# A change to a kernel

A Trainium2 kernel in raw Bass. Each change is traced through the code before it is run; then its result is given, and at the end why.

## The inputs

From the reference program:

~~~python
D_MODEL = 1024
BATCH = 1
SEQ = 512
DEPTH = 2
RW_HEADS = 8
RW_HEAD_DIM = 64
RW_WIDTH = RW_HEADS * RW_HEAD_DIM
RW_DECAY_RANK = 64
RW_ICLR_RANK = 64
RW_GATE_RANK = 128
RW_COLS = 3 * RW_WIDTH + RW_DECAY_RANK + RW_ICLR_RANK + RW_GATE_RANK
RW_GN_EPS = 64e-5
RET_HEADS = 4
RET_QK_DIM = 64
RET_V_DIM = 128
RET_QK_WIDTH = RET_HEADS * RET_QK_DIM
RET_V_WIDTH = RET_HEADS * RET_V_DIM
RET_COLS = 2 * RET_QK_WIDTH + 2 * RET_V_WIDTH
RET_CHUNK = 128
ROPE_BASE = 10000.0
SG_GROUPS = 4
SG_CHUNK = 128
SG_WIDTH = 512
SG_GROUP_DIM = SG_WIDTH // SG_GROUPS
SG_COLS = 2 * SG_WIDTH
N_BRANCH = 3
BRANCH_WIDTH = 512
GATE_COLS = N_BRANCH * D_MODEL
IN_COLS = RW_COLS + RET_COLS + SG_COLS + GATE_COLS
D_FF = 2816
CONV_WIDTH = 3
EPS = 1e-6
DEPTH_2 = 1
MEM_LEN = 256
HEAD_DIM = 64
CONV_CH = D_MODEL // 4
ATTN_HEADS = (3 * D_MODEL // 4) // HEAD_DIM
ATTN_WIDTH = ATTN_HEADS * HEAD_DIM
MIX_WIDTH = CONV_CH + ATTN_WIDTH
IN_WIDTH = 2 * CONV_CH + 3 * ATTN_WIDTH
MEM_HEADS = 4
def setup_inputs(seed=0):
    out = dict(first_inputs(seed))
    for name, value in second_inputs(seed + 1).items():
        if name != "x":
            out[name + "_2"] = value
    return out
def setup_inputs(seed=0):
    import zlib
    import numpy as np
    out = dict(_drawn_inputs(seed))
    spreads = {}
    factors = {'rw_w_up': 8.0,
     'rw_a0': 2.961,
     'rw_k_k': 3.79,
     'rw_k_a': 2.928,
     'rw_lnx_g': 2.936,
     'sg_ln_g': 3.261,
     'sg_ln_b': 5.347,
     'conv_ln_g_2': 3.464,
     'conv_ln_b_2': 4.935,
     'conv_out_g_2': 4.209,
     'xattn_norm_g_2': 8.0,
     'mem_norm_g_2': 8.0,
     'b_group_2': 26.408,
     'b_router_2': 58.08,
     'final_norm_g_2': 7.918,
     'moe_norm_g_2': 8.0}
    for name, (base, spread) in spreads.items():
        noise = np.random.default_rng([zlib.crc32(name.encode()), seed]).standard_normal(out[name].shape)
        drawn = base * np.exp(spread * noise) if base else spread * noise
        out[name] = __import__('jax').numpy.asarray(drawn.astype(out[name].dtype))
    for name, factor in factors.items():
        out[name] = (out[name] * factor).astype(out[name].dtype)
    return out
~~~

## The kernel

This version passes the check below. Parts that the changes do not touch are left out, as marked.

~~~python
from contextlib import ExitStack
import numpy as np
import concourse.bass as bass
from concourse import mybir
F32 = mybir.dt.float32
F32R = mybir.dt.float32r
ALU = mybir.AluOpType
ACT = mybir.ActivationFunctionType
AX = mybir.AxisListType
P = 128
D = 1024
S = 512
KD = D // P
DEPTH = 2
RW_W = 512
RW_T = 14
PAIRS = RW_W // P
C = 64
NCH = S // C
LEVELS = 5
# ... lines 21 to 64 left out
def flat(ap):
    return ap.rearrange("p a b -> p (a b)")
# ... lines 67 to 70 left out
def next_high(nc, T, act, t):
    act.wait_ge(T.sems["next"]["w_full"][0], 16)
    raw = T.w[:, 0, 0:KD * 256].rearrange("p (k c) -> p k c", k=KD)[:, :, t * P:t * P + P]
    nc.scalar.copy(T.next_hi[:, t, :, :], raw).then_inc(T.sems["next"]["w_hi"], 1)
# ... lines 75 to 87 left out
def sem_set(nc, ctx, prefix, names):
    named, every = {}, []
    for n in names.split():
        n, _, k = n.partition("*")
        made = [ctx.enter_context(nc.semaphore(f"{prefix}_{n}{i if k else ''}")) for i in range(int(k or 1))]
# ... lines 93 to 99 left out
FRONT_CHUNKS = 17
FRONT_SEMS = ("w_full*2 w_hi w_lo done half took*2 clock mean_ready "
# ... lines 102 to 107 left out
class FrontWork:
    def __init__(self, nc, T, homes):
        def at(home, skip, name, *shape, dt=F32):
            return over(nc, home + skip * 1024, "front_" + name, *shape, dt=dt)
        y_sg, y_rw, p, alpha, runs, beta, bonus, spare = homes
# ... lines 113 to 138 left out
def front_phase(nc, T, f, stale, weights, layer, R, homes, y_ret, y_sg):
    p, nxt = R.p, T.sems["next"]
    jobs, half = 2 * FRONT_CHUNKS, KD // 2
    col = lambda name, j: T.lc[:, LCOLS[name][0] + j:LCOLS[name][0] + j + 1]
    B = FrontWork(nc, T, homes)
# ... lines 144 to 148 left out
    with ExitStack() as ctx:
        def part(name, *shape, dt=F32):
            return ctx.enter_context(nc.sbuf_tensor(f"front_{name}_{layer}", [P, *shape], dt))
# ... lines 152 to 170 left out
        def _(sync):
# ... lines 172 to 174 left out
            sync.dma_start(R.masks[:, :, :], T.dram["rmask"]).then_inc(f["masks_loaded"], 16)
            sync.dma_start(B.wsT[:, :], T.dram["sg_wT"][ds(layer, 1)].rearrange("l p c -> p (l c)")).then_inc(
                f["sg_loaded"], 16)
            sync.dma_start(B.causal[:, :], T.dram["causal"]).then_inc(f["sg_loaded"], 16)
            sync.dma_start(B.rows[:, :, :].rearrange("p a b -> p (a b)"),
                           T.dram["sg_rows"][ds(layer, 1), 0:2 * S].to_broadcast([P, 2 * S])).then_inc(
                               f["sg_loaded"], 16)
            for c in range(2, FRONT_CHUNKS):
# ... lines 183 to 189 left out
                if c == 10:
                    sync.wait_ge(f["ret_done"], RET_HEADS)
                    sync.dma_start(B.up[:, :], R.up()[:, 0, :]).then_inc(f["prep_loaded"], 16)
# ... lines 193 to 197 left out
        def _(pool):
            def low(n):
# ... lines 200 to 202 left out
                nc.gpsimd.tensor_tensor(split(w_lo, c, t), raw(c, t), split(w_hi, c, t).bitcast(F32),
                                        ALU.subtract).then_inc(f["w_lo"], 1)
# ... lines 205 to 228 left out
        def _(pe):
            def tokens_job(n):
# ... lines 231 to 238 left out
                for m in range(4):
# ... lines 240 to 249 left out
                    if t == 1 and m == 1:
                        mm.then_inc(f["half"], 1)
# ... lines 252 to 319 left out
            def sum_kk(j):
                if j:
                    pe.wait_ge(f["guarded"], j)
                else:
                    pe.wait_ge(f["decay_ready"], PAIRS)
                    pe.wait_ge(f["rate_ready"], PAIRS)
# ... lines 326 to 355 left out
        def _(act):
            def high(n):
# ... lines 358 to 362 left out
                nc.scalar.copy(split(w_hi, c, t), raw(c, t)).then_inc(f["w_hi"], 1)
            def high_h(ks):
                for k in ks:
                    act.wait_ge(f["h_scaled"], k + 1)
                    nc.scalar.copy(B.early_hi[:, k, :], B.scaled(k)).then_inc(f["early_hi"], 1)
            def keep_high_h(ks):
                act.wait_ge(f["done"], Z_JOBS)
                for k in ks:
                    act.wait_ge(f["early_hi"], k + 1)
                    nc.scalar.copy(T.h_hi[:, k, :], B.early_hi[:, k, :].bitcast(F32)).then_inc(f["copied_hi"], 1)
            def take_tokens(n, b):
                c = n // 2
                dst, x = (vt, 2 * b), c - 2
                if c >= 7:
                    dst, x = (v, 2 * b), c - 7
# ... lines 378 to 445 left out
            def take_rk(j):
# ... lines 447 to 449 left out
                nc.scalar.copy(R.bonus[:, j, :], T.ps[7][:, :]).then_inc(f["rk_taken"], 1)
            rsqrt(act, f["r_rooted"], 0, B.r[:, :], T.ps[6][:, :], 1.0 / D, T.eps(EPS))
            for n in range(jobs):
# ... lines 453 to 455 left out
                if token_chunk(c) and t == 1:
                    act.wait_ge(f["half"], TOKEN_CHUNKS.index(c) + 1)
# ... lines 458 to 490 left out
        def _(dve):
# ... lines 492 to 570 left out
            def betas(j):
                kk, beta = R.alpha[:, j, :], R.beta[:, j, :]
# ... lines 573 to 578 left out
            def bonus(j):
# ... lines 580 to 595 left out
            def low_h():
                for k in range(KD):
                    dve.wait_ge(f["early_hi"], k + 1)
                    nc.vector.tensor_tensor(B.early_lo(k), B.scaled(k), B.early_hi[:, k, :].bitcast(F32),
                                            ALU.subtract).then_inc(f["early_lo"], 1)
# ... lines 601 to 610 left out
            for out, first, count in ((one_less_ka, "k_a", 4), (one_less_mu, "mu", 12)):
                columns = T.lc[:, LCOLS[first][0]:LCOLS[first][0] + count]
# ... lines 613 to 625 left out
            link(nc.vector.memset(R.runs[:, :, :, 0:1], 1.0))
# ... lines 627 to 644 left out
            bonus(0)
            betas(1)
            bonus(1)
            guard(3)
            betas(2)
            bonus(2)
            betas(3)
            bonus(3)
            bias_group(2)
            bias_group(3)
            gate_group(2)
            gate_group(3)
def rwkv_chunk_phases(nc, T, pre, rec, R, home, fetch_first):
    U = 2 * PAIRS
    heads = (slice(0, C), slice(C, 2 * C))
    def sb(kb, name, *shape):
        return over(nc, home + kb * 1024, "rec_" + name, *shape)
    def own_buffers(X, units):
        X.LT, X.X, X.XT, X.T1, X.BT0, X.BT1 = (units(n) for n in "LT X XT T1 BT0 BT1".split())
        X.AkT, X.bT, X.kT, X.vT, X.AbrT, X.AkrT = (units(n) for n in "AkT bT kT vT AbrT AkrT".split())
        X.BT = X.BT0, X.BT1
        return X
    spare = iter(range(12))
    weights = T.w.rearrange("p s c -> p (s c)")
    def in_weights(_):
        i = next(spare)
        return weights[:, i * S:i * S + S].rearrange("p (u c) -> p u c", u=U)
    own = iter((86, 88, 90, 92, 94, 96, 98, 100, 102, 116, 118, 120))
    sets = (own_buffers(Named(), lambda n: sb(next(own), n, U, C)), own_buffers(Named(), in_weights))
    M, Rs, Un = sb(122, "M", PAIRS, C), sb(123, "Rs", PAIRS, C), sb(124, "Un", PAIRS, C)
    rmask = R.masks
    def mask(n):
        return rmask[:, n, :].unsqueeze(1).to_broadcast([P, U, C])
    ident = mask(LEVELS + 4)
    def units(bank):
# ... lines 680 to 685 stand in the diff
        with nc.Block() as block:
            @block.sync
            def _(sync):
                if c == 0:
                    fetch_first(sync)
                    clear(sync, rec["stale"])
                else:
# ... lines 693 to 708 stand in the diff
                    nc.gpsimd.memset(M[:, :, :], 0.0)
# ... lines 710 to 716 stand in the diff
                                                ALU.mult).then_inc(pre[s]["bt_ready"], 1)
# ... lines 718 to 804 stand in the diff
        def of_set(t, s):
            return flat(t[:, 2 * s:2 * s + 2, :])
        with nc.Block() as block:
            @block.sync
            def _(sync):
                for s in range(2):
                    clear(sync, pre[s])
            @block.tensor
            def _(pe):
                for n in range(4):
                    now = chunk_tokens(4 * c + n)
                    def add(kind, lhs, rhs, start, stop, which=(0, 1)):
                        for i in range(2):
                            for s in which:
                                for h in range(2):
                                    q = token_half(s, h) if kind in (RIGHT, SOLVED) else heads[h]
                                    mm = nc.tensor.matmul(region(kind, s)[q, i * C:i * C + C], lhs(s, i, h),
                                                          rhs(s, i, h), start=start and i == 0, stop=stop and i == 1)
                        return mm
                    own = lambda a, b: (lambda s, i, h: (a, b)[s][token_half(s, h), 2 * n + i, :])
                    by_token = lambda t: (lambda s, i, h: t[token_half(s, h), 2 * s + i, :])
                    state = lambda s, i, h: M[heads[h], 2 * s + i, :]
                    features = lambda t: (lambda s, i, h: t[heads[h], 2 * s + i, now])
                    A, B = sets
                    values = own(A.vT, B.vT)
                    add(RIGHT, own(A.AkT, B.AkT), values, True, False).then_inc(rec["part_done"], 1)
                    if n:
                        pe.wait_ge(rec["state_ready"], n)
                    pe.wait_ge(rec["part_done"], 3 * n + 1)
                    add(RIGHT, features(R.alpha), state, False, True).then_inc(rec["right_done"], 1)
                    add(CHANGE, own(A.kT, B.kT), values, True, False)
                    if n:
                        pe.wait_ge(rec["y_taken"], 2 * n)
                    add(Y, values, own(A.AkrT, B.AkrT), True, False).then_inc(rec["part_done"], 1)
                    for s in range(2):
                        pe.wait_ge((rec["right_taken"], rec["right_taken_dve"])[s], n + 1)
                        add(SOLVED, own(A.XT, B.XT), by_token(Rs), True, True, (s,)).then_inc(rec["u_done"], 1)
                    pe.wait_ge(rec["part_done"], 3 * n + 2)
                    add(Y, state, features(R.rho), False, False).then_inc(rec["part_done"], 1)
                    pe.wait_ge(rec["u_taken"], n + 1)
                    pe.wait_ge(rec["u_taken_dve"], n + 1)
                    add(CHANGE, own(A.bT, B.bT), by_token(Un), False, True).then_inc(rec["change_done"], 1)
                    pe.wait_ge(rec["part_done"], 3 * n + 3)
                    add(Y, by_token(Un), own(A.AbrT, B.AbrT), False, True).then_inc(rec["y_done"], 1)
            @block.scalar
            def _(act):
                for n in range(4):
                    act.wait_ge(rec["right_done"], n + 1)
                    nc.scalar.copy(of_set(Rs, 0), region(RIGHT, 0)).then_inc(rec["right_taken"], 1)
# ... lines 854 to 856 left out
                    for s in range(2):
                        nc.scalar.copy(R.y[:, 2 * s:2 * s + 2, chunk_tokens(4 * c + n)],
                                       region(Y, s).rearrange("p (j t) -> p j t", j=2)).then_inc(rec["y_taken"], 1)
            @block.vector
            def _(dve):
                for n in range(4):
# ... lines 863 to 874 left out
                    nc.vector.tensor_tensor(M[:, :, :], M[:, :, :],
                                            R.runs[:, :, 4 * c + n, C:C + 1].to_broadcast([P, PAIRS, C]),
                                            ALU.mult).then_inc(rec["state_ready"], 1)
RWKV_PRE_SEMS = "turned turned_taken t1_done t1_taken lt_ready bt_ready dve products masked x_ready xt_ready step_done"
# ... lines 879 to 883 left out
BACK_ORDER = (1, 2, 0)
# ... lines 885 to 896 left out
def back_fetch(T, sems, layer):
    def fetch(sync, c):
        s, full = c % 2, sems["w_full"][c % 2]
        if c < 12:
            part = pick(T.dram["w_merge"], layer, 4 * BACK_ORDER[c // 4] + c % 4)
            sync.dma_start(T.merge_first[:, :] if c == 0 else T.w[:, s, 0:12 * 256], part).then_inc(full, 16)
        elif c < 16:
            for t in range(2):
                sync.dma_start(T.w[:, s, t * KD * P:(t + 1) * KD * P],
                               pick(T.dram["w_out"], layer, 2 * (c - 12) + t)).then_inc(full, 16)
        elif c < 38:
            sync.dma_start(T.w[:, s, 0:KD * 256], pick(T.dram["ffn_up"], layer, c - 16)).then_inc(full, 16)
        else:
            sync.dma_start(T.w[:, s, 0:FT * P], pick(T.dram["ffn_down"], layer, c - 38)).then_inc(full, 16)
# ... lines 911 to 927 left out
def back_phase(nc, T, f, stale, layer, R, y_ret, y_sg, home, gain):
    B = BackWork(nc, home)
# ... lines 930 to 959 left out
    with nc.Block() as block:
        @block.sync
        def _(sync):
            clear(sync, stale)
            clear(sync, nxt)
            sync.dma_start(B.up[:, :], R.up()[:, 1, :]).then_inc(f["loaded"], 16)
# ... lines 966 to 968 left out
            for c in range(3, BACK_CHUNKS):
                sync.wait_ge(f["w_lo"], BACK_LAST[c - 2] + 1)
                fetch(sync, c)
                if c == 13:
                    sync.wait_ge(f["out_done"], PAIRS)
                    sync.dma_start(B.taps[:, :, :], T.dram["ffn_conv"][ds(layer, 1)].rearrange(
                        "l p j c -> p (l j) c")).then_inc(f["taps_loaded"], 16)
                    sync.dma_start(T.ng2[:, :], pick(T.dram["next_gains"], layer + 1)).then_inc(nxt["gains"], 16)
# ... lines 977 to 984 left out
        def _(pool):
            def low(n):
                pool.wait_ge(f["w_hi"], n + 1)
                nc.gpsimd.tensor_tensor(split(B.w_lo, n), raw(n), split(B.w_hi, n).bitcast(F32),
                                        ALU.subtract).then_inc(f["w_lo"], 1)
# ... lines 990 to 992 left out
        def _(pe):
# ... lines 994 to 1006 left out
            def gate_and_branch(i):
# ... lines 1008 to 1014 left out
                tiles = [[t[:, k, :] for k in range(y_tiles[b].start, y_tiles[b].stop)] for t in (B.y_hi, B.y_lo)]
                passes(2 * i + 1, T.ps[bank + 1][:, :], *tiles, every, True, True).then_inc(f["done"], 1)
# ... lines 1017 to 1025 left out
            def out_gates():
                pe.wait_ge(f["loaded"], 16)
                pe.wait_ge(f["rooted"], PAIRS)
# ... lines 1029 to 1031 left out
            def sum_squares(x, first):
                nc.tensor.matmul(T.ps[6][:, :], T.ones[:, :], x, start=first, stop=not first).then_inc(f["x_summed"], 1)
            def out_tile(m):
                n = OUTS + m
                if m == 0:
                    pe.wait_ge(f["gate_done"], PAIRS)
                    pe.wait_ge(f["out_done"], PAIRS)
# ... lines 1039 to 1120 left out
        def _(act):
            def high(n):
                if n < BACK_JOBS:
                    c = back_chunk(n)
                    act.wait_ge(f["w_full"][c % 2], back_loaded(c))
                    nc.scalar.copy(split(B.w_hi, n), raw(n)).then_inc(f["w_hi"], 1)
            def high_y(tiles):
                for k in range(tiles.start, tiles.stop):
                    nc.scalar.copy(B.y_hi[:, k, :], y[k]).then_inc(f["y_hi"], 1)
# ... lines 1130 to 1141 left out
            def high_m(m):
                act.wait_ge(f["added"], 16 + m + 1)
                nc.scalar.copy(B.m_hi[:, m, :], B.merged[:, m, :]).then_inc(f["m_hi"], 1)
# ... lines 1145 to 1159 left out
            for i in range(24):
# ... lines 1161 to 1173 left out
                if i == 9:
                    act.wait_ge(f["out_done"], PAIRS)
# ... lines 1176 to 1214 left out
        def _(dve):
            link = Chain(dve, f["clock"])
            def low_y(tiles, before):
                for n, k in enumerate(range(tiles.start, tiles.stop)):
                    dve.wait_ge(f["y_hi"], before + n + 1)
                    nc.vector.tensor_tensor(B.y_lo[:, k, :], y[k], B.y_hi[:, k, :].bitcast(F32),
                                            ALU.subtract).then_inc(f["y_lo"], 1)
# ... lines 1222 to 1227 left out
            def finish_out(j):
                yj = y_rw[:, j, :]
                dve.wait_ge(f["rooted"], PAIRS + j + 1)
# ... lines 1231 to 1249 left out
            def low_m(m):
                dve.wait_ge(f["m_hi"], m + 1)
                nc.vector.tensor_tensor(B.m_lo[:, m, :], B.merged[:, m, :], B.m_hi[:, m, :].bitcast(F32),
                                        ALU.subtract).then_inc(f["m_lo"], 1)
# ... lines 1254 to 1256 left out
            def add_square(m, n):
                dve.wait_ge(f["x_squared"], n + 1)
                square = B.next_sq if n > m else B.x_sq
                first = square[:, 0, :] if m == 1 else B.sq_sum
                if m > 1:
                    dve.wait_ge(f["sq_added"], m - 1 + (KD - 2) * (n > m))
                nc.vector.tensor_tensor(B.sq_sum, first, square[:, m % 2, :], ALU.add).then_inc(f["sq_added"], 1)
            def convolve(j):
# ... lines 1265 to 1281 left out
                product, hi, lo = B.conv[:, 2 * s, :], B.made_hi[:, j, :], B.made_lo[:, j, :]
                link(nc.vector.tensor_tensor(product, product, B.conv[:, 2 * s + 1, :], ALU.mult))
                link(nc.vector.tensor_copy(hi, product))
                nc.vector.tensor_tensor(lo, product, hi.bitcast(F32), ALU.subtract).then_inc(f["made"], 1)
# ... lines 1286 to 1300 left out
            for m in range(KD):
# ... lines 1302 to 1304 left out
                nc.vector.scalar_tensor_tensor(out=h_lo[:, m, :], in0=xT[:, m, :], scalar=gain[:, m:m + 1],
                                               in1=h_hi[:, m, :].bitcast(F32), op0=ALU.mult,
                                               op1=ALU.subtract).then_inc(f["u_lo"], 1)
# ... lines 1308 to 1317 left out
            for m in range(KD):
# ... lines 1319 to 1321 left out
                nc.vector.scalar_tensor_tensor(out=h_lo[:, m, :], in0=xT[:, m, :], scalar=T.ng[:, m:m + 1],
                                               in1=h_hi[:, m, :].bitcast(F32), op0=ALU.mult,
                                               op1=ALU.subtract).then_inc(f["z_lo"], 1)
                if 1 <= m <= KD - 2:
                    add_square(m, KD + m)
def swap_halves(sync, out, x, sem):
    for first in range(0, P, 32):
        other = first ^ 32
        sync.dma_start(out[first:first + 32], x[other:other + 32]).then_inc(sem, 16)
# ... lines 1331 to 1337 left out
def over(nc, home, name, *shape, dt=F32):
    return nc.alloc_sbuf_tensor_at(f"{name}_{nc.next_id()}", [P, *shape], dt, offset=home).ap()
def shared(nc, ctx, dram):
    def sb(name, *shape):
        return ctx.enter_context(nc.sbuf_tensor(name, [P, *shape], F32))
    T = Named()
    T.dram = dram
    T.xT = sb("xT", KD, S)
    T.hT_home = next_home(nc)
    T.hT = sb("hT", KD, S)
    T.w_home = next_home(nc)
    T.w = sb("w", 2, 12 * 256)
    T.ident, T.head_ones, T.ones = sb("ident", P), sb("head_ones", P), sb("ones", P)
    T.lc, T.scalars, T.g2 = sb("layer_cols", NLCOL), sb("scalars", 4), sb("gains2", NGCOL)
    T.ng = sb("next_gain", KD)
    T.eps = lambda e: T.scalars[:, (EPS, GN_EPS, LN_EPS).index(e):][:, 0:1]
    T.half_17ln2 = T.scalars[:, 3:4]
    T.ps = [ctx.enter_context(nc.psum_tensor(f"bank{i}", [P, 512], F32)) for i in range(8)]
# ... lines 1356 to 1359 left out
    T.h_hi = over(nc, T.hT_home, "h_hi", KD, S, dt=F32R)
    T.h_lo = ctx.enter_context(nc.sbuf_tensor(f"h_lo_{nc.next_id()}", [P, KD, S], F32R))
    T.ng2 = over(nc, next_home(nc) + 133 * 1024, "next_gains", 2 * KD)
    T.next_hi_home = next_home(nc) + 114 * 1024
    T.next_hi = over(nc, T.next_hi_home, "next_hi", 2, KD, P, dt=F32R)
# ... lines 1365 to 1368 left out
def start_phase(nc, T, sems):
    with nc.sbuf_tensor([P, KD, S], F32) as sq, nc.Block() as block:
        @block.sync
        def _(sync):
# ... lines 1373 to 1376 left out
            loads = [(T.scalars[:, :], T.dram["scalars"]), (T.ident[:, :], T.dram["ident4"][:, 0:P]),
                     (T.head_ones[:, :], T.dram["head_ones"]), (T.g2[:, :], T.dram["gains2"])]
            for dst, src in loads:
                sync.dma_start(dst, src).then_inc(sems["loaded"], 16)
# ... lines 1381 to 1409 left out
        def _(dve):
            dve.wait_ge(T.sems["next"]["gains"], 16)
            nc.vector.tensor_tensor(T.ng[:, :], T.ng2[:, 0:KD], T.ng2[:, KD:2 * KD], ALU.mult).then_inc(
                sems["gains_made"], 1)
            dve.wait_ge(sems["gains_made"], 1)
            for k in range(KD):
                dve.wait_ge(sems["z_hi"], k + 1)
                nc.vector.scalar_tensor_tensor(out=T.h_lo[:, k, :], in0=T.xT[:, k, :], scalar=T.ng[:, k:k + 1],
                                               in1=T.h_hi[:, k, :].bitcast(F32), op0=ALU.mult,
                                               op1=ALU.subtract).then_inc(sems["z_lo"], 1)
def block_one(nc, T):
    with ExitStack() as ctx:
        layers(nc, ctx, T)
def layers(nc, ctx, T):
    ss = lambda prefix, names: sem_set(nc, ctx, prefix, names)
    back, start = ss("back", BACK_SEMS), ss("start", START_SEMS)
    front, pre, rec = (ss("front", FRONT_SEMS), (ss("pre0", RWKV_PRE_SEMS), ss("pre1", RWKV_PRE_SEMS)),
                       ss("rec", RWKV_REC_SEMS))
    stale = {"all": start["all"] + back["all"]}
    rec["stale"] = front
    d = T.dram
    start_phase(nc, T, start)
    for layer in range(DEPTH):
        gain = lambda name: T.lc[:, LCOLS[name][0]:LCOLS[name][1]]
        w_in = lambda c: pick(d["w_in"], layer, c)
        with ExitStack() as rw:
            homes = []
            def keep(name, *shape):
                homes.append(next_home(nc))
                return rw.enter_context(nc.sbuf_tensor(f"{name}_{layer}", [P, *shape], F32))
# ... lines 1440 to 1449 stand in the diff
            R.y = y_rw
            rest = next_home(nc)
            with nc.sbuf_tensor(f"front_spare_{layer}", [P, 28 * 256], F32):
                front_phase(nc, T, front, stale, w_in, layer, R, (*homes[1:8], rest), y_ret, y_sg)
            rwkv_chunk_phases(nc, T, pre, rec, R, homes[0], lambda sync: back_fetch(T, back, layer)(sync, 0))
            with nc.sbuf_tensor(f"back_rest_{layer}", [P, 47 * 256], F32):
                back_phase(nc, T, back, rec, layer, R, y_ret, y_sg, homes[0], gain("norm2_g"))
    T.after_layers = back
MID_CHUNKS = 31
MID_JOBS = 2 * MID_CHUNKS
MID_TOKENS = (3, 6, 9, 15, 16, 17, 18)
MEM_K, MEM_V, OUT_2, CROSS, CROSS_OUT = 22, 30, 38, 46, 54
PAIR_JOBS = (4, 8, 10, 14, 16, 20)
TURNED = tuple(n for first in PAIR_JOBS for n in (first, first + 1))
V_JOBS = (7, 13, 19)
ATT_PAIRS = 6
ATT_STEPS = tuple(range(8, 22)) + (23, 24, 25, 26, 28, 29, 30, 31, 33, 34)
ATT_VALUES = tuple(ATT_STEPS[4 * g] for g in range(1, ATT_PAIRS)) + (35,)
TAPS_FIRST, TAPS_STEPS = 6, 15
BAND = 3 * P + S
MID_SEMS = ("w_full*2 w_hi w_lo done took*2 tables_loaded band_loaded conv_loaded mem_loaded clock "
            "x_squared x_summed first_rooted both_summed both_rooted r_ready x_scaled "
            "angles tables scaled_tables swapped*2 half_rotated cos_done rotated r_turned r_taken "
            "mem_hi mem_lo mem_squared mem_summed mem_rooted mem_turned mem_taken "
            "scored masked maxed exped normed_act inverted normed swung swung_act swung_dve summed "
            "a_kept a_squared a_added a_total a_rooted a_hi a_lo early_lo "
            "gate_scaled gate_sig tapped conv_done conv_summed centred var_summed conv_rooted conv_scaled conv_silu "
# ... lines 1477 to 1481 left out
class MidWork:
    def __init__(self, nc, T, home):
        def at(skip, name, *shape, dt=F32):
            return over(nc, home + int(skip * 1024), "mid_" + name, *shape, dt=dt)
# ... lines 1486 to 1498 left out
        self.mem_lo = [over(nc, T.w_home + (12 * s + KD) * 1024, "mid_mem_lo", 4, MEM_LEN, dt=F32R) for s in (0, 1)]
# ... lines 1500 to 1506 left out
class Routing:
    def __init__(self, nc, T, home):
        E, G = N_EXPERTS, N_GROUPS
        top = [home]
        def at(skip, name, *shape, dt=F32):
            return over(nc, home + int(skip * 1024), "moe_" + name, *shape, dt=dt)
        def then(name, *shape, dt=F32):
            made = over(nc, top[0], "moe_" + name, *shape, dt=dt)
# ... lines 1515 to 1523 left out
        self.before, self.slots = then("before", P), then("slots", SLOTS)
# ... lines 1525 to 1547 left out
def mid_phase(nc, T, f, stale, home, M, moe):
    B = MidWork(nc, T, home)
# ... lines 1550 to 1552 left out
    xT, half = T.xT, KD // 2
    z_hi, z_lo = T.h_hi, T.h_lo
    gain = lambda name, k: T.g2[:, GCOLS[name][0] + k:GCOLS[name][0] + k + 1]
    heads = (slice(0, 64), slice(64, P))
# ... lines 1557 to 1581 left out
    with nc.Block() as block:
        @block.sync
        def _(sync):
# ... lines 1585 to 1587 left out
            sync.dma_start(B.pos[:, :], T.dram["positions"].to_broadcast([P, S])).then_inc(f["tables_loaded"], 16)
# ... lines 1589 to 1592 left out
            for c in range(2, MID_CHUNKS):
# ... lines 1594 to 1602 left out
                if c == OUT_2 // 2 + 2:
                    sync.wait_ge(f["done"], OUT_2)
                    for dst, src in ((M.wr[:, :, :], T.dram["router_w"]),
# ... lines 1606 to 1608 left out
                        sync.dma_start(dst, src).then_inc(f["route_loaded"], 16)
# ... lines 1610 to 1615 left out
        def _(pool):
            def low(n):
                if n >= 2:
                    pool.wait_ge(f["w_hi"], n - 1)
                nc.gpsimd.tensor_tensor(split(B.w_lo, n), raw(n), split(B.w_hi, n).bitcast(F32),
                                        ALU.subtract).then_inc(f["w_lo"], 1)
# ... lines 1622 to 1649 left out
        def _(pe):
            def columns(n, bank, hi, lo, ks, start, stop):
                first, last = ks[0], ks[-1]
# ... lines 1653 to 1744 left out
            def scores(g, s):
# ... lines 1746 to 1751 left out
                else:
                    pe.wait_ge(f["masked"], 8 * g + 4)
# ... lines 1754 to 1758 left out
            def swing(g, u):
                if u == 0:
                    pe.wait_ge(f["masked"], 8 * g + 8)
# ... lines 1762 to 1816 left out
            def cross_scores(h):
                first = 2 + 2 * (h % 2)
# ... lines 1819 to 1996 left out
        def _(act):
            def high(n):
                if n < MID_JOBS:
# ... lines 2000 to 2004 left out
                    nc.scalar.copy(split(B.w_hi, n), raw(n)).then_inc(f["w_hi"], 1)
            def root(sem, before, out, sums, scale, eps):
                rsqrt(nc.scalar, f[sem], before, out, sums, scale, T.eps(eps))
            def take(n):
                c, t = n // 2, n % 2
                bank = T.ps[t]
                if n < 4:
                    nc.scalar.copy(B.ag[:, n, :], bank[:, :]).then_inc(f["took"][t], 1)
                elif n in TURNED:
                    nc.scalar.copy(pair(n), bank[:, :]).then_inc(f["took"][t], 1)
# ... lines 2015 to 2029 left out
                elif CROSS <= n < CROSS_OUT:
                    nc.scalar.copy(B.q[:, n - CROSS, :], bank[:, :]).then_inc(f["took"][t], 1)
# ... lines 2032 to 2056 left out
            def take_swung(g, u):
                for j in (0, 2):
                    act.wait_ge(f["swung"], 8 * g + 4 * u + j + 1)
                    nc.scalar.copy(B.pT[:, u, j, :], T.ps[2 + j][:, :]).then_inc(f["swung_act"], 1)
            def put(g):
                act.wait_ge(f["summed"], g + 1)
                if g < 3:
                    nc.scalar.copy(B.a[:, g, :], T.ps[6][:, :]).then_inc(f["a_kept"], 1)
# ... lines 2065 to 2082 left out
            def cross_take(h):
                act.wait_ge(f["x_swung"], 2 * h + 1)
                nc.scalar.copy(B.x_pT[:, h % 2, 0, :], T.ps[6][:, :]).then_inc(f["x_swung_act"], 1)
            def cross_high(h):
                for e in range(2):
                    act.wait_ge(f["x_out"], 2 * h + e + 1)
                    nc.scalar.copy(T.h_hi[:, 2 * h + e, :], T.ps[2 + 2 * (h % 2) + e][:, :]).then_inc(f["o_hi"], 1)
# ... lines 2090 to 2100 left out
            def high_tile(k):
                act.wait_ge(f["tile_turned"], k + 1)
                nc.scalar.copy(M.tile(M.h_hi, k), T.ps[2 + k % 3][:, :].rearrange("p (m c) -> p m c", m=4)).then_inc(
# ... lines 2104 to 2106 left out
            for n in range(MID_JOBS):
# ... lines 2108 to 2131 left out
                if n == 5:
                    act.wait_ge(f["r_turned"], 1)
                    nc.scalar.copy(B.r_col[:, :], T.ps[5][:, 0:4]).then_inc(f["r_taken"], 1)
# ... lines 2135 to 2138 left out
                if n == 7:
                    act.wait_ge(f["mem_turned"], 1)
                    nc.scalar.copy(B.rm_col[:, :], T.ps[5][:, 0:2]).then_inc(f["mem_taken"], 1)
# ... lines 2142 to 2164 left out
                if n == 32:
                    for t in range(2):
                        act.wait_ge(f["conv_normed"], t + 1)
                        nc.scalar.copy(T.h_hi[:, t, :], acc[:, t, :]).then_inc(f["conv_hi"], 1)
# ... lines 2169 to 2201 left out
                if n == MID_JOBS - 2:
                    act.wait_ge(f["logits_summed"], last)
                    nc.scalar.copy(M.lgT[0:W, :], T.ps[6][0:W, :]).then_inc(f["logits_taken"], 1)
# ... lines 2205 to 2210 left out
        def _(dve):
# ... lines 2212 to 2251 left out
            def low_mem():
                for k in range(KD):
                    dve.wait_ge(f["mem_hi"], k + 1)
                    nc.vector.scalar_tensor_tensor(out=mem_lo(k), in0=B.mem[:, k, :], scalar=gain("mem_norm_g_2", k),
                                                   in1=B.mem_hi[:, k, :].bitcast(F32), op0=ALU.mult,
                                                   op1=ALU.subtract).then_inc(f["mem_lo"], 1)
# ... lines 2258 to 2267 left out
            def mask_scores(g, s):
                if g == 0 and s == 0:
                    dve.wait_ge(f["band_loaded"], 16)
                for u in range(2):
                    for m in (2 * s, 2 * s + 1):
                        dve.wait_ge(f["scored"], 4 * g + m + 1)
                        nc.vector.tensor_tensor_reduce(
                            out=B.sc[:, u, m, :], in0=T.ps[2 + 2 * (m % 2) + u][:, :],
                            in1=B.band[:, P * (3 - m):P * (3 - m) + S], scale=1.0, scalar=-3e38, op0=ALU.add,
                            op1=ALU.max, accum_out=B.st[:, g % 2, 0, 4 * u + m:4 * u + m + 1]).then_inc(f["masked"], 1)
                    dve.wait_ge(f["masked"], 8 * g + 4 * s + 2 * u + 2)
# ... lines 2279 to 2535 left out
def experts_phase(nc, T, sems, stale, M, quads, first_quad, first=False):
# ... lines 2537 to 2541 left out
    with nc.Block() as block:
# ... lines 2543 to 2548 left out
        def in_loop(eng, n, first=0):
# ... lines 2550 to 2599 left out
        def _(pe):
# ... lines 2601 to 2666 left out
            def turn(g, s, b):
                pe.wait_ge(sems["made"], g + 1)
                for f in range(4):
                    mm = nc.tensor.transpose(up_banks[0][:, f * P:f * P + P], mid[:, f * P:f * P + P],
                                             T.ident[:, :])
                mm.then_inc(sems["mid_turned"], 1)
                for m in range(4):
                    mm = nc.tensor.transpose(y_banks[1][:, m * P:m * P + P],
                                             sel[:, s, m, W2 * b:W2 * b + W2].bitcast(F32), T.ident[:, :])
                mm.then_inc(sems["selT_done"], 1)
# ... lines 2677 to 2872 left out
def block_two(nc, T, out):
    stored = T.sems["stored"]
    gain = lambda name: T.g2[:, GCOLS[name][0]:GCOLS[name][1]]
    with ExitStack() as ctx:
        mid, moe = sem_set(nc, ctx, "mid", MID_SEMS), sem_set(nc, ctx, "moe", MOE_SEMS)
        home = next_home(nc)
        ctx.enter_context(nc.sbuf_tensor("mid_rest", [P, 134 * 256 - 64], F32))
# ... lines 2880 to 2898 left out
        T = shared(nc, ctx, dram)
        T.sems = shared_sems(nc, ctx)
# ... lines 2901 to 2943 left out
def layout(a):
# ... lines 2945 to 2959 left out
    first = np.arange(RW_T, RW_T + 20)
# ... lines 2961 to 2979 left out
    tiles = weight_chunks(a["w_in_2"][0], P).reshape(-1, P, KD, P)
# ... lines 2981 to 3005 left out
def kernel(**inputs):
# ... lines 3007 to 3010 left out
    dram = {name[3:]: nc.dram_tensor(name, a.shape, mybir.dt.from_np(a.dtype), kind="ExternalInput").ap()
# ... lines 3012 to 3016 left out
~~~

## The check

Each version is built for the chip and then run in the instruction-level simulator with its race detector on. The run must end, and the outputs must be finite and agree with the reference within bounds. A version can fail by a data race, a semaphore race, a deadlock, NaN or inf, wrong values, a read of memory that it has not written, or a refusal by the build. The simulator fills memory that was never written with NaN and refuses most reads of bytes that still belong to an earlier tile. The race detector takes semaphore waits and drains, with what follows from them, as order. Queue order serves between TensorE's matmuls and transposes, except in the row-tile case below; on another engine it does not order a compute instruction's write after an earlier compute instruction's read, whatever the distance. It also counts as data races, when nothing orders them, two engines on one PSUM bank and 32-partition quadrant, reads included; two matmuls from different row tiles of one tiling mode into one bank and quadrant; and two Pool instructions in which different Q7 cores both read or both write the same 16 partitions, the cores being counted from each operand's start partition. A wait on an engine's compute instruction covers its earlier compute instructions. Most reads of SBUF or PSUM bytes last written under another tensor's name are refused, padding included.

## Change 1, to the kernel above

~~~diff
--- before.py
+++ after.py
@@ -680,6 +680,7 @@
         return T.ps[bank][:, :].rearrange("p (u c) -> p u c", u=U)
     def chunk_tokens(n):
         return slice(n * C, n * C + C)
+    rho_alpha = R.rho_alpha
     def token_half(s, h):
         return heads[h ^ s]
     for c in range(NCH // 4):
@@ -693,16 +694,25 @@
                     clear(sync, rec)
             @block.scalar
             def _(act):
-                for n in range(3):
-                    for s, B in enumerate(sets):
-                        act.wait_ge(pre[s]["turned"], n + 1)
-                        nc.scalar.copy(flat((B.bT, B.kT, B.vT)[n][:, :, :]), T.ps[4 * s + n][:, :]).then_inc(
-                            pre[s]["turned_taken"], 1)
+                def take_turned(k, s):
+                    t = (sets[s].bT, sets[s].kT, sets[s].vT)[k]
+                    act.wait_ge(pre[s]["turned"], k + 1)
+                    for e in range(2):
+                        for h in range(2):
+                            src = T.ps[4 * s + k % 2][heads[e], :].rearrange("p (i m h c) -> p i m h c", i=2, m=2, h=2)
+                            dst = t[token_half(s, h), :, :].rearrange("p (m e i) c -> p e i m c", m=2, e=2, i=2)
+                            nc.scalar.copy(dst[:, e, :, :, :], src[:, :, :, h, :]).then_inc(pre[s]["turned_taken"], 1)
+                take_turned(0, 0)
+                take_turned(0, 1)
                 for lev in range(LEVELS):
                     for s, B in enumerate(sets):
+                        if lev == 0:
+                            take_turned(1, s)
                         act.wait_ge(pre[s]["t1_done"], lev + 1)
-                        nc.scalar.copy(flat(B.T1[:, :, :]), T.ps[4 * s + 3][:, :]).then_inc(
+                        nc.scalar.copy(flat(B.T1[:, :, :]), T.ps[4 * s + 2][:, :]).then_inc(
                             pre[s]["t1_taken"], 1)
+                        if lev == 1:
+                            take_turned(2, s)
             @block.gpsimd
             def _(pool):
                 if c == 0:
@@ -710,7 +720,7 @@
                 for lev in range(LEVELS):
                     for s, B in enumerate(sets):
                         if lev == 0:
-                            pool.wait_ge(pre[s]["lt_ready"], 1)
+                            pool.wait_ge(pre[s]["lt_ready"], 2)
                         if lev >= 2:
                             pool.wait_ge(pre[s]["t1_done"], lev - 1)
                         nc.gpsimd.tensor_tensor(B.BT[lev % 2][:, :, :], B.LT[:, :, :], mask(3 + lev),
@@ -718,87 +728,102 @@
             @block.vector
             def _(dve):
                 links = [Chain(dve, pre[s]["dve"]) for s in range(2)]
-                def take_product(s, n):
-                    B = sets[s]
-                    dve.wait_ge(pre[s]["products"], n + 2)
-                    nc.vector.tensor_tensor((B.AkT, B.AbrT, B.AkrT)[n][:, :, :], units(4 * s + n), mask(min(n, 1)),
-                                            ALU.mult).then_inc(pre[s]["masked"], 1)
+                def masked_half(out, s, bank, part, n):
+                    src = T.ps[4 * s + bank][:, :].rearrange("p (u k c) -> p u k c", u=4, k=2)[:, :, part, :]
+                    wide = rmask[:, n, :].unsqueeze(1).to_broadcast([P, 4, C])
+                    u = 4 * (bank % 2)
+                    return nc.vector.tensor_tensor(out[:, u:u + 4, :], src, wide, ALU.mult)
+                def take_late(half):
+                    for s, B in enumerate(sets):
+                        dve.wait_ge(pre[s]["products"], 2)
+                        masked_half(B.AkT, s, half, 1, 0)
+                        masked_half(B.AkrT, s, half, 0, 1)
                 for s, B in enumerate(sets):
                     dve.wait_ge(pre[s]["products"], 1)
-                    nc.vector.tensor_tensor(B.LT[:, :, :], units(4 * s + 3), mask(0), ALU.mult).then_inc(
-                        pre[s]["lt_ready"], 1)
+                    for half in range(2):
+                        masked_half(B.LT, s, 2 + half, 1, 0).then_inc(pre[s]["lt_ready"], 1)
                 for s, B in enumerate(sets):
-                    dve.wait_ge(pre[s]["lt_ready"], 1)
+                    dve.wait_ge(pre[s]["lt_ready"], 2)
                     links[s](nc.vector.tensor_tensor(B.XT[:, :, :], B.LT[:, :, :], mask(2), ALU.mult))
                     nc.vector.tensor_tensor(B.XT[:, :, :], ident, B.XT[:, :, :], ALU.subtract).then_inc(
                         pre[s]["xt_ready"], 1)
                     dve.wait_ge(pre[s]["xt_ready"], 1)
                     nc.vector.transpose(flat(B.X[:, :, :]), flat(B.XT[:, :, :])).then_inc(pre[s]["x_ready"], 1)
-                for s in range(2):
-                    take_product(s, 0)
+                    for half in range(2):
+                        masked_half(B.AbrT, s, 2 + half, 0, 1).then_inc(pre[s]["masked"], 1)
                 for lev in range(LEVELS):
+                    if lev == LEVELS - 1:
+                        take_late(1)
                     for s, B in enumerate(sets):
                         dve.wait_ge(pre[s]["step_done"], lev + 1)
                         if lev < LEVELS - 1:
-                            nc.vector.tensor_tensor(B.X[:, :, :], B.X[:, :, :], units(4 * s),
+                            nc.vector.tensor_tensor(B.X[:, :, :], B.X[:, :, :], units(4 * s + 3),
                                                     ALU.subtract).then_inc(pre[s]["x_ready"], 1)
                         else:
                             dve.wait_ge(pre[s]["xt_ready"], LEVELS)
-                            nc.vector.tensor_tensor(B.XT[:, :, :], B.XT[:, :, :], units(4 * s), ALU.subtract)
+                            nc.vector.tensor_tensor(B.XT[:, :, :], B.XT[:, :, :], units(4 * s + 3), ALU.subtract)
                     if lev < LEVELS - 1:
                         for s, B in enumerate(sets):
                             dve.wait_ge(pre[s]["x_ready"], lev + 2)
                             nc.vector.transpose(flat(B.XT[:, :, :]), flat(B.X[:, :, :])).then_inc(
                                 pre[s]["xt_ready"], 1)
-                        take_product(lev % 2, 1 + lev // 2)
+                    if lev == LEVELS - 2:
+                        take_late(0)
             @block.tensor
             def _(pe):
-                def unit_order():
-                    return ((s, n, h) for n in range(U) for s in range(2) for h in range(2))
-                def of(t, s, n, h):
-                    return t[heads[h], 2 * s + n % 2, chunk_tokens(4 * c + n // 2)]
-                def product(bank, lhs, rhs):
-                    for s, n, h in unit_order():
-                        mm = nc.tensor.matmul(T.ps[4 * s + bank][token_half(s, h), n * C:n * C + C], of(lhs, s, n, h),
-                                              of(rhs, s, n, h), start=True, stop=True)
-                        if n == U - 1 and h == 1:
-                            mm.then_inc(pre[s]["products"], 1)
-                def turn(bank, src):
-                    for s, n, h in unit_order():
-                        mm = nc.tensor.matmul(T.ps[4 * s + bank][token_half(s, h), n * C:n * C + C], of(src, s, n, h),
-                                              T.ident[heads[h], heads[h]], start=True, stop=True)
-                        if n == U - 1 and h == 1:
-                            mm.then_inc(pre[s]["turned"], 1)
-                value = R.p[:, 8:12, :]
-                product(3, R.beta, R.alpha)
-                for bank, src in enumerate((R.beta, R.kappa, value)):
-                    turn(bank, src)
-                for bank, (lhs, rhs) in enumerate(((R.kappa, R.alpha), (R.beta, R.rho), (R.kappa, R.rho))):
+                def products(first_bank, lhs):
+                    for n in range(U):
+                        now, bank, at = chunk_tokens(4 * c + n // 2), first_bank + n // 4, n % 4 * 2 * C
+                        for s in range(2):
+                            j = 2 * s + n % 2
+                            for h, q in enumerate(heads):
+                                mm = nc.tensor.matmul(T.ps[4 * s + bank][token_half(s, h), at:at + 2 * C],
+                                                      lhs[q, j, now], rho_alpha[q, :, j, now], start=True, stop=True)
+                            if n == U - 1:
+                                mm.then_inc(pre[s]["products"], 1)
+                def turn(k, src):
                     for s in range(2):
-                        pe.wait_ge(pre[s]["turned_taken"], bank + 1)
-                    product(bank, lhs, rhs)
+                        for i in range(2):
+                            for m in range(2):
+                                tokens = slice((4 * c + 2 * m) * C, (4 * c + 2 * m + 2) * C)
+                                at = (2 * i + m) * P
+                                mm = nc.tensor.transpose(T.ps[4 * s + k % 2][:, at:at + P], src[:, 2 * s + i, tokens],
+                                                         T.ident[:, :])
+                        mm.then_inc(pre[s]["turned"], 1)
+                products(2, R.beta)
+                turn(0, R.beta)
+                turn(1, R.kappa)
                 for lev in range(LEVELS):
                     for s, B in enumerate(sets):
                         pe.wait_ge(pre[s]["bt_ready"], lev + 1)
                         pe.wait_ge(pre[s]["x_ready"], lev + 1)
                         if lev == 0:
-                            pe.wait_ge(pre[s]["lt_ready"], 1)
+                            pe.wait_ge(pre[s]["lt_ready"], 2)
+                            pe.wait_ge(pre[s]["masked"], 1)
                         for n in range(U):
                             for q in heads:
-                                mm = nc.tensor.matmul(T.ps[4 * s + 3][q, n * C:n * C + C], B.BT[lev % 2][q, n, :],
+                                mm = nc.tensor.matmul(T.ps[4 * s + 2][q, n * C:n * C + C], B.BT[lev % 2][q, n, :],
                                                       B.X[q, n, :], start=True, stop=True)
                         mm.then_inc(pre[s]["t1_done"], 1)
                     for s, B in enumerate(sets):
                         pe.wait_ge(pre[s]["t1_taken"], lev + 1)
                         pe.wait_ge(pre[s]["xt_ready"], lev + 1)
                         if lev == 0:
-                            pe.wait_ge(pre[s]["masked"], 1)
+                            pe.wait_ge(pre[s]["masked"], 2)
                         lhs, rhs = (B.XT, B.T1) if lev < LEVELS - 1 else (B.T1, B.XT)
                         for n in range(U):
                             for q in heads:
-                                mm = nc.tensor.matmul(T.ps[4 * s][q, n * C:n * C + C], lhs[q, n, :],
+                                mm = nc.tensor.matmul(T.ps[4 * s + 3][q, n * C:n * C + C], lhs[q, n, :],
                                                       rhs[q, n, :], start=True, stop=True)
                         mm.then_inc(pre[s]["step_done"], 1)
+                    if lev == 0:
+                        for s in range(2):
+                            pe.wait_ge(pre[s]["turned_taken"], 4)
+                        turn(2, R.p[:, 8:12, :])
+                    if lev == 2:
+                        for s in range(2):
+                            pe.wait_ge(pre[s]["turned_taken"], 12)
+                        products(0, R.kappa)
         RIGHT, SOLVED, CHANGE, Y = range(4)
         def region(kind, s):
             return T.ps[kind + 4 * s][:, 0:2 * C]
@@ -1440,10 +1465,13 @@
             y_ret, y_sg, y_rw = (keep(n, 4, S) for n in ("y_ret", "y_sg", "y_rw"))
             R = Named()
             R.up = lambda: pick4(d["rw_up"], layer)
-            R.p = keep("rw_p", RW_T, S)
-            R.alpha, R.runs = keep("rw_alpha", PAIRS, S), keep("rw_runs", PAIRS, NCH, C + 1)
-            rw.enter_context(nc.sbuf_tensor(f"rw_gap_{layer}", [P, S - PAIRS * NCH], F32))
-            R.beta, R.bonus = keep("rw_beta", PAIRS, S), keep("rw_bonus", PAIRS, S)
+            inputs = flat(keep("rw_inputs", 31, S)[:, :, :])
+            def view(first, tiles):
+                return inputs[:, first * S:(first + tiles) * S].rearrange("p (t c) -> p t c", t=tiles)
+            R.p, R.alpha, R.beta, R.bonus = (view(*v) for v in ((0, RW_T), (14, PAIRS), (23, PAIRS), (27, PAIRS)))
+            R.runs = inputs[:, 18 * S:18 * S + PAIRS * NCH * (C + 1)].rearrange("p (j n t) -> p j n t", j=PAIRS, n=NCH)
+            R.rho_alpha = view(0, 2 * RW_T).rearrange("p (k t) c -> p k t c", k=2)
+            homes += [homes[3] + first * 4 * S for first in (14, 18, 23, 27)]
             T.merge_first = over(nc, homes[0] + 104 * 1024, "merge_first", 12 * 256)
             R.masks = over(nc, homes[0] + 131 * 1024 + 256, "rw_masks", LEVELS + 5, C)
             R.rho, R.kappa = R.p[:, 0:4, :], R.p[:, 4:8, :]
~~~

### Trace

1. The hunks in order.
   - `rho_alpha = R.rho_alpha` is a new name.
   - ACT: `take_turned(k, s)` reads bank `4*s + k%2`, writes bT/kT/vT and adds 4 to `turned_taken`. T1 is now copied from bank 4s+2.
   - Pool: waits `lt_ready` 2.
   - DVE: `masked_half` and `take_late` replace `take_product`; step results come from bank 4s+3.
   - PE: `products` with 128 output columns, `turn` by transposes, new waits on `masked` 1 and 2 and on `turned_taken` 4 and 12, T1 in bank 4s+2, steps in 4s+3.
   - `layers`: one tensor `rw_inputs` of 31 tiles with views, and `homes` extended.

2. Layout in `layers`. Before, the tiles were 14 for p, 4 for alpha, 4·8·65 = 2080 elements for runs, a gap of 512 − 32 = 480 (together 5 tiles), then 4 and 4: 31 tiles, 63488 bytes. The new tensor has the same size. Views start at 0, 14, 18, 23, 27; runs end at 18·512 + 2080 = 11296, below beta at 11776. `first * 4 * S` is 2048 bytes a tile, so `homes[1:8]` is y_sg, y_rw, p, alpha, runs, beta, bonus as `FrontWork` unpacks it. Writers and readers of p, alpha, runs, beta and bonus all go through the one name. The addresses and names agree.

3. Is `rho_alpha` indexed correctly? It covers tiles 0 to 27 as k=2, t=14. With j in 0..3, k=0 gives tile j (rho) and k=1 gives tile 14+j (alpha). `rho_alpha[q, :, j, now]` is [64, 2, 64], with a step of 7168 elements between the two, within 16 bits. The tiles above 17 are not read by it. The operand is legal: 64 rows for both operands and 128 output columns.

4. Products. n=0 goes to `first_bank`, columns 0..127; n=3 to columns 384..511; n=4 to the next bank, column 0; n=7 ends it at 511. So 4 units × (rho 64, alpha 64). `masked_half` views "(u k c)" with u=4, k=2; `u = 4 * (bank % 2)` gives units 0..3 for banks 2 and 0, 4..7 for banks 3 and 1. LT takes part 1 (beta·alpha, mask 0), AbrT part 0 (beta·rho, mask 1), AkT part 1 of kappa (mask 0), AkrT part 0 (mask 1). The removed lines used the same products with `mask(min(n, 1))`, so the values match.

5. Turning. Transpose (i, m) takes `src[:, 2s+i, (4c+2m)*64 : +128]`, giving rows e·64+token and columns (h, feature) at (2i+m)·128. ACT reads rows `heads[e]`, view "(i m h c)", and writes rows `token_half(s, h)`, units 4m+2e+i. The old unit n held chunk n//2 and pair n%2: chunk 2m+e, pair i gives n = 4m+2e+i. For e=1, i=0, m=1, n=6, chunk 3: correct. Both sides are [64, 2, 2, 64]. The four copies cover both row halves and all 8 units. The input and output may begin on different halves of the partitions; ACT reads PSUM and writes SBUF, each operand with its own start. The transposes are fp32 in and out, which PSUM takes by the Trainium skill's PSUM page.

6. Can PE overwrite a bank still being read? Bank 4s+2 holds LT half 0 and AbrT half 0. T1 at lev 0 waits `lt_ready` 2 and `masked` 1; `masked` 1 is the AbrT half 0 read, after both LT halves. Bank 4s+3 is written by step 0 after `masked` 2, the AbrT half 1 read. Both closed by those waits.

7. Later levels. The step at lev writes bank 4s+3 after `xt_ready` lev+1. The DVE read of the previous step precedes `x_ready` lev+1, which precedes that transpose. T1 at lev+1 writes bank 4s+2 after step lev, which waited `t1_taken` lev+1. The T1 buffer is rewritten after `t1_done` lev+2, and that matmul follows the step that read T1; a wait on a compute instruction covers earlier compute instructions of its engine.

8. Banks 0 and 1. `turn(0)` fills 4s, `turn(1)` fills 4s+1. `turn(2)` rewrites 4s after `turned_taken` 4 for both s, and the ACT order take 0, take 1, take 2 makes 4 mean that take 0 is finished. `products(0, R.kappa)` rewrites both after 12 = 3·4. `take_late` waits `products` 2, whose increment per s is on n=7, after all of that s. While DVE reads banks 0 and 1 at the end of lev 3, PE uses 2 and 3, and ACT reads 2. No engine pair meets on one bank.

9. Do row tiles collide? For s=1, `products` writes partitions 0..63 from row tile 64, and T1 writes them from row tile 0, in bank 6. The wait on `lt_ready`, set by DVE after `products` 1, orders them; `masked` 2 does the same for bank 7. Within `products` each half always comes from one row tile. Transposes use the full array in banks 0 and 1, and the 12 wait separates them from the kappa products.

10. Could the waits close a cycle? PE issues `turn(0)` and `turn(1)` before lev 0, so ACT's `take_turned(1, s)`, ahead of the lev 0 T1 copy, is met. `take_turned(2, s)` comes after T1 of lev 1; `turn(2)` is issued after lev 0 with only 4 required. PE after lev 2 needs 12, reached once ACT finishes lev 1. DVE waits `products` 2 after its lev 3 work, when PE has passed lev 2. At the last level `xt_ready` reaches 1 + 4 = 5 = `LEVELS`. `x_ready` also counts to 5. All are satisfied, and each semaphore has one incrementing engine.

11. DVE chain and lost waits. The XT line still waits `lt_ready`, now 2, and Pool's BT reads all of LT after 2. The removed `masked` increment on AkT and AkrT leaves `take_late` without one. Its readers are in the following `nc.Block()`, as the reader of the last XT subtraction is, which also carries no increment; the block's end must therefore order DVE before PE for either. vT and kT by ACT are also ordered by `turned_taken` 12 up to the second products. AkT halves write disjoint units, so no DVE self-conflict.

12. Forecast. No fault stands. The riskiest new access is T1's write into bank 4s+2, which still holds the beta products for AbrT; `pe.wait_ge(pre[s]["masked"], 1)` closes it. Remaining doubt lies in unprinted uses of `R.p` and the other views. The version is expected to pass.

Verdict before the run: it passes the check (chance of passing: 87 in 100).

### Result

The version passed the check.

## Why change 1 passed

A near version read memory that it had not written, or went out of bounds:

~~~text
RuntimeError: Attempt to read data for sbuf tensor rec_rho_alpha_2393_2394 (id: 86) accessed memory that's potentially conflicting with
  - rw_p_0 (line 1464, 
~~~

From that version to this one:

~~~diff
--- before.py
+++ after.py
@@ -681,5 +681,5 @@
     def chunk_tokens(n):
         return slice(n * C, n * C + C)
-    rho_alpha = over(nc, home + 24 * 1024, "rec_rho_alpha", 2, RW_T, S)
+    rho_alpha = R.rho_alpha
     def token_half(s, h):
         return heads[h ^ s]
@@ -1466,8 +1466,11 @@
             R = Named()
             R.up = lambda: pick4(d["rw_up"], layer)
-            R.p = keep("rw_p", RW_T, S)
-            R.alpha, R.runs = keep("rw_alpha", PAIRS, S), keep("rw_runs", PAIRS, NCH, C + 1)
-            rw.enter_context(nc.sbuf_tensor(f"rw_gap_{layer}", [P, S - PAIRS * NCH], F32))
-            R.beta, R.bonus = keep("rw_beta", PAIRS, S), keep("rw_bonus", PAIRS, S)
+            inputs = flat(keep("rw_inputs", 31, S)[:, :, :])
+            def view(first, tiles):
+                return inputs[:, first * S:(first + tiles) * S].rearrange("p (t c) -> p t c", t=tiles)
+            R.p, R.alpha, R.beta, R.bonus = (view(*v) for v in ((0, RW_T), (14, PAIRS), (23, PAIRS), (27, PAIRS)))
+            R.runs = inputs[:, 18 * S:18 * S + PAIRS * NCH * (C + 1)].rearrange("p (j n t) -> p j n t", j=PAIRS, n=NCH)
+            R.rho_alpha = view(0, 2 * RW_T).rearrange("p (k t) c -> p k t c", k=2)
+            homes += [homes[3] + first * 4 * S for first in (14, 18, 23, 27)]
             T.merge_first = over(nc, homes[0] + 104 * 1024, "merge_first", 12 * 256)
             R.masks = over(nc, homes[0] + 131 * 1024 + 256, "rw_masks", LEVELS + 5, C)
~~~

The change lets one matmul read rho and alpha together, through an access whose two parts are 14 tiles (7168 elements) apart. The most fragile point is the tensor name under which that operand reaches bytes written earlier as `R.p` and `R.alpha`.

The near version formed it with `over(nc, home + 24 * 1024, "rec_rho_alpha", 2, RW_T, S)`. The three kept tensors of 4 × 512 floats before `rw_p` take 24 KiB, so this was the right address. But it was a new tensor name over bytes belonging to `rw_p_0`, and the message refuses the read, naming both.

The deciding rule is the check's own: most reads of bytes last written under another tensor's name are refused, this matmul operand's among them.

Here `keep("rw_inputs", 31, S)` makes one tensor, and `R.p`, `R.alpha` and `R.rho_alpha` are all slices of `inputs`, so writer and reader share a name. Tiles 0 and 14 are rho and alpha, as before.

The extended `homes` keeps the four later addresses where they were. The regrouped PSUM banks hold through the `masked` 1 and 2 and `turned_taken` 4 and 12 waits on PE. How a chip would treat the aliased read was not run.

The trace in hindsight. Step 2 decided it: it found one name behind p, alpha, runs, beta and bonus, and step 3 placed rho and alpha at tiles j and 14+j. Step 8 is loose where it has DVE reading "banks 0 and 1 at the end of lev 3": `take_late(0)` reads bank 0 there, while `take_late(1)` reads bank 1 at the head of lev 4. Nothing follows from it, since PE is past `products(0, R.kappa)` by then. Step 2 rested on front-phase writers that are left out, and step 11 inferred that the block's end orders DVE before PE. The pass settles both doubts for the simulator.

To carry over. When a change reads several existing tensors through one wider access, check that the bytes were written under the same tensor name as the new operand; most reads at the right address under a second name are refused by this checker.
